# A change to a kernel

A Trainium2 kernel in raw Bass. Each change is traced through the code before it is run; then its result is given, and at the end why.

## The inputs

From the reference program:

~~~python
D_MODEL = 1024
BATCH = 1
SEQ = 256
DEPTH = 2
N_A_LAYERS = (DEPTH + 1) // 2
N_B_LAYERS = DEPTH // 2
DIFF_HEAD_DIM = 64
DIFF_V_DIM = 2 * DIFF_HEAD_DIM
DIFF_HEADS = D_MODEL // DIFF_V_DIM
MOBA_HEAD_DIM = 64
MOBA_HEADS = D_MODEL // MOBA_HEAD_DIM
MOBA_BLOCK = 256
MOBA_TOPK = 3
D_FF = 4 * D_MODEL
REL_BUCKETS = 32
REL_MAX_DIST = 128
REL_HEADS = 2 * DIFF_HEADS
Q_BLOCK = 128
DEEPNORM_ALPHA = (2 * DEPTH) ** 0.25
DEEPNORM_BETA = (8 * DEPTH) ** -0.25
LN_EPS = 1e-5
N_MIXERS = 2
N_HEADS = 16
HEAD_DIM = 64
ATTN_WIDTH = N_HEADS * HEAD_DIM
NSA_KV_GROUPS = 4
NSA_Q_PER_GROUP = N_HEADS // NSA_KV_GROUPS
CMP_BLOCK = 32
CMP_STRIDE = 16
CMP_HIDDEN = 2 * HEAD_DIM
SLC_BLOCK = 64
SLC_TOPK = 16
WINDOW = 512
FORCE_SCORE = 1.0e4
NSA_IN_COLS = ATTN_WIDTH + 6 * NSA_KV_GROUPS * HEAD_DIM + 3 * N_HEADS
FOX_IN_COLS = 3 * ATTN_WIDTH + N_HEADS
FOX_F_BIAS_INIT = 3.0
ROPE_THETA = 10000.0
PEER_HEADS = 8
PEER_N_KEYS = 128
PEER_N_EXPERTS = PEER_N_KEYS * PEER_N_KEYS
def setup_inputs(seed=0):
    out = dict(first_inputs(seed))
    for name, value in second_inputs(seed + 1).items():
        if name != "x":
            out[name + "_2"] = value
    return out
def setup_inputs(seed=0):
    import zlib
    import numpy as np
    out = dict(_drawn_inputs(seed))
    spreads = {}
    factors = {'lam_a': 8.0,
     'subln_a': 8.0,
     'l0_attn_norm_2': 6.565,
     'l0_cmp_pe_k_2': 8.0,
     'l0_cmp_pe_v_2': 8.0,
     'l0_ffn_norm_2': 8.0,
     'l0_peer_wq_2': 3.946,
     'l0_peer_keys_2': 3.954,
     'l0_peer_u_2': 4.386,
     'l0_peer_v_2': 3.958,
     'l1_attn_norm_2': 6.081,
     'l1_f_bias_2': 4.15,
     'l1_ffn_norm_2': 8.0,
     'l1_peer_wq_2': 4.276,
     'l1_peer_keys_2': 4.287,
     'l1_peer_u_2': 4.701,
     'l1_peer_v_2': 4.228,
     'final_norm_2': 2.791}
    for name, (base, spread) in spreads.items():
        noise = np.random.default_rng([zlib.crc32(name.encode()), seed]).standard_normal(out[name].shape)
        drawn = base * np.exp(spread * noise) if base else spread * noise
        out[name] = __import__('jax').numpy.asarray(drawn.astype(out[name].dtype))
    for name, factor in factors.items():
        out[name] = (out[name] * factor).astype(out[name].dtype)
    return out
~~~

## The kernel

This version passes the check below. Parts that the changes do not touch are left out, as marked.

~~~python
from contextlib import ExitStack
import math
import numpy as np
import concourse.bass as bass
from concourse import mybir
F32 = mybir.dt.float32
F32R = mybir.dt.float32r
U32 = mybir.dt.uint32
ALU = mybir.AluOpType
ACT = mybir.ActivationFunctionType
AX = mybir.AxisListType
P = 128
# ... lines 13 to 17 left out
NC = 512
PANEL = KT * NC
HD = 64
HEADS = 16
PAIRS = HEADS // 2
ALPHA = (2 * 2) ** 0.25
LN_EPS = 1e-5
RMS_EPS = 1e-6
LAM_INIT = 0.8 - 0.6 * math.exp(0.0)
NEG = -1.0e30
LOWEST = -3.0e38
SCALE = HD ** -0.5
BUCKETS, MAX_DIST = 32, 128
GROUPS, PER_GROUP = 4, 4
CMP_BLOCK, CMP_STRIDE = 32, 16
N_CMP = (SEQ - CMP_BLOCK) // CMP_STRIDE + 1
CW = 16
CMP_KT = CMP_BLOCK * HD // P
P_HEADS, N_KEYS, TOPK = 8, 128, 16
SLOTS = P_HEADS * TOPK
RING = 8
S_COLS = P + SEQ
MLP_CH = D_FF // NC
PCOLS = 3 * D
LINE = 384
SEQUENCE = (["in0"] * 6 + ["out0"] * 2 + ["mlp0"] * 16 + ["in1"] * 6 + ["out1"] * 2 + ["mlp1"] * 16
            + ["nsa"] * 5)
N_PANELS = len(SEQUENCE)
FIRST = {name: SEQUENCE.index(name) for name in SEQUENCE}
CMP, NSA_OUT, WQ0, FOX, WQ1 = (N_PANELS + n for n in (0, 4, 6, 10, 18))
SLICE = 4
TICKS = SLOTS // SLICE
WINDOWS = [(layer, t) for layer in range(2) for t in range(TILES)]
BATCH = 4
BATCHES = HEADS // BATCH
FRONT_BANKS, SHADOW_BANKS = range(2, 8), range(2, 6)
def in_batch(kind, t, b):
# ... lines 55 to 73 stand in the diff
        names = in_batch("S", t, i) if i < NSA_BATCHES else []
        names = names + ([f"O{i - 2}"] if i >= 2 else [])
        names = names + (in_batch("P", t, i - 1) if 1 <= i <= NSA_BATCHES else [])
        plan.append((6 + i, names))
    return plan + [(16, ["o0", "o1"]), (17, ["u0"]), (18, ["u1"])]
def fox_plan(t):
    plan = [(2, ["x0", "x1"]), (3, ["f", "q0"]), (4, ["q1", "Q0"]), (5, ["c", "k0", "Q1"]),
            (6, ["k1", "K0"]), (7, ["v0", "K1"]), (8, ["v1"])]
    for i in range(BATCHES + 2):
        names = in_batch("S", t, i) if i < BATCHES else []
        names = names + ([f"O{i - 2}"] if i >= 2 else [])
        names = names + (in_batch("P", t, i - 1) if 1 <= i <= BATCHES else [])
        plan.append((9 + i, names))
    return plan + [(15, ["o0", "o1"]), (16, ["u0"]), (17, ["u1"])]
def added_late(plan):
    return sorted([(tick + 1 + (name[0] in "fu"), name) for tick, names in plan for name in names], key=lambda m: m[0])
LATE_ROUTE = [(20, ["y0", "y1"]), (21, ["w0"]), (22, ["W0", "w1", "s0"]), (23, ["W1", "w2", "s1"]),
              (24, ["W2", "w3", "s2"]), (25, ["W3"]), (26, ["s3"])]
STAGES = [("middle", -20, list(enumerate(MIDDLE))),
          ("route00", -1, [(0, ["y0", "y1", "i0", "j0", "t0", "i1", "j1", "t1", "w1", "w2", "W1", "s1", "w3", "W2", "s2", "W3", "s3"])]),
          ("nsa1", 0, nsa_plan(1)), ("route01", 1, LATE_ROUTE),
          ("fox0", TICKS, fox_plan(0)), ("route10", TICKS, LATE_ROUTE),
          ("fox1", 2 * TICKS, fox_plan(1)), ("route11", 2 * TICKS, LATE_ROUTE)]
ORDER = [(stage, name) for stage, _, plan in STAGES for _, names in plan for name in names if name[0] != "!"]
NUMBER = {key: n for n, key in enumerate(ORDER)}
N_MIDDLE = sum(key[0] == "middle" for key in ORDER)
BANK = [FRONT_BANKS[n % len(FRONT_BANKS)] if n < N_MIDDLE else SHADOW_BANKS[n % len(SHADOW_BANKS)]
        for n in range(len(ORDER))]
def held_before(n, bank):
    return max((m for m in range(n) if BANK[m] == bank), default=None)
def by_dve(key):
    return key[1][0] in ("TGCceSOu" if key[0] == "middle" else "fSOu")
EMPTIED = {key: sum(by_dve(k) == by_dve(key) for k in ORDER[:n + 1]) for n, key in enumerate(ORDER)}
WEIGHTS = {"w": 0, "i": 0, "q": 0, "k": 2, "v": 4, "u": 6}
IN_ROWS = [("route00", name) for name in ("i0", "w2", "w3")]
USES = [(key, part) for key in ORDER if key[1][0] in "wqkvuH" and key not in IN_ROWS
        for part in range(2 if key[1][0] == "H" else 1)]
SOFTENED = [(stage, int(name[1])) for stage, name in ORDER if name[0] == "O"]
NORM_NUMBER = {("nsa", 0): 1, ("nsa", 1): 2, ("fox", 0): 3, ("ffn1", 0): 4, ("fox", 1): 5, ("ffn1", 1): 6}
def panel_source(key, part=0):
    stage, name = key
    if name[0] == "H":
        return CMP + 2 * int(name[1]) + part
    if stage in ("middle", "nsa1"):
# ... lines 118 to 166 left out
def shape_constants():
# ... lines 168 to 185 left out
    tok = np.arange(SEQ).reshape(TILES, P).T
# ... lines 187 to 203 left out
GAIN_ROWS = [(0, 2), (2, 2), (4, 2), (6, 2), (8, 1), (9, 1), (10, 1), (11, 1), (12, 1)]
# ... lines 205 to 228 left out
def build(nc, x, panels, gains, consts, line_consts, rel_bias, lam, subln, small, fbias, keys, u0, v0, u1, v1, out,
# ... lines 230 to 232 left out
    with ExitStack() as ctx:
        def sb(name, shape, dt=F32):
            return ctx.enter_context(nc.sbuf_tensor(name, shape, dt))
        def sem(name):
            return ctx.enter_context(nc.semaphore(name))
# ... lines 238 to 248 left out
        gates = sb("gates", [P, TILES, 3 * HEADS])
# ... lines 250 to 308 left out
        S = [z(2, S_COLS) for _ in range(2)]
# ... lines 310 to 316 left out
        blk = [z(CMP_KT, 2, CW) for _ in range(4)]
# ... lines 318 to 388 left out
        in_rows_landed = [sem(f"panel_in_rows{n}_landed") for n in range(len(IN_ROWS))]
# ... lines 390 to 394 left out
        xt_done = sem("xt_done")
        lambda_ready = sem("lambda_ready")
        xt_hi = sem("xt_hi")
        xt_ready = sem("xt_ready")
        normed = sem("normed")
        squares_ready = sem("squares_ready")
        head_sums = sem("head_sums")
        root_ready = sem("root_ready")
        hi_ready = sem("hi_ready")
        lo_ready = sem("lo_ready")
        hidt_hi = sem("hidt_hi")
        proj_ready = sem("proj_ready")
        proj_read = sem("proj_read")
        small_done = sem("small_done")
        staged = sem("staged")
        qk_done = sem("qk_done")
        qk_ready = sem("qk_ready")
        s_done = sem("s_done")
        s_read = sem("s_read")
        max_ready = sem("max_ready")
        p_ready = sem("p_ready")
        pt_done = sem("pt_done")
        pt_ready = sem("pt_ready")
        o_done = sem("o_done")
        o_read = sem("o_read")
        up_done = sem("up_done")
        hid_ready = sem("hid_ready")
        hidt_done = sem("hidt_done")
        hidt_ready = sem("hidt_ready")
        down_done = sem("down_done")
        roped = sem("roped")
        twinned = sem("twinned")
        gate_logits = sem("gate_logits")
# ... lines 428 to 433 stand in the diff
        bank_filled = sem("bank_filled")
        act_emptied = sem("act_emptied")
        dve_emptied = sem("dve_emptied")
        xn_ready = sem("xn_ready")
        folded = sem("folded")
        gate_in = sem("gate_in")
        gate_log = sem("gate_log")
        logf_ready = sem("logf_ready")
        peak_ready = sem("peak_ready")
        soft_ready = sem("soft_ready")
        gates_ready = sem("gates_ready")
        final_ready = sem("final_ready")
        u_landed = [sem(f"u_landed{s}") for s in range(RING)]
        v_landed = [sem(f"v_landed{s}") for s in range(WIDE)]
        u_used = sem("u_used")
        v_used = sem("v_used")
        last_weights_ready = sem("last_weights_ready")
        routed = sem("routed")
        logits_ready = sem("logits_ready")
        exps_ready = sem("exps_ready")
        diag_ready = sem("diag_ready")
        waits_passed = sem("waits_passed")
        PRIMED = [qk_done, s_done, s_read, pt_done, o_done, o_read, pt_ready, qk_ready]
        AHEAD = 2
        class Phases:
            def __init__(self, eng):
                self.eng, self.n = eng, 0
            def __call__(self):
                self.n += 1
                self.eng.drain().then_inc(phase_end, 1)
                self.eng.wait_ge(phase_end, 4 * self.n)
        def apart(eng, *waits):
            for s, value in waits:
# ... lines 467 to 483 left out
        def block_of(key):
            return 0 if key[0] in ("middle", "fox0") else 1, int(key[1][1]), 2
# ... lines 486 to 499 left out
        def emptied(eng, key):
            eng.wait_ge(dve_emptied if by_dve(key) else act_emptied, EMPTIED[key])
        block = ctx.enter_context(nc.Block())
        @block.sync
        def _(sp):
            def load_tokens(t):
                sp.dma_start(h[:, t, :], x[t * P:(t + 1) * P, :]).then_inc(tokens_landed[t], 16)
            def load(n, half, slot):
                at = slice(half * PANEL // 2, (half + 1) * PANEL // 2)
                sp.dma_start(ring[:, slot, at], panels[n, :, at]).then_inc(landed[slot][half], 16)
            sp.dma_start(ident, consts[:, 0:P]).then_inc(ident_landed, 16)
            load_tokens(0)
            load(0, 0, 0)
            load_tokens(1)
            load(0, 1, 0)
            for dst, src in ((cst[:, P:], consts[:, P:]), (xn[:, 0, 0:2 * LINE], line_consts), (rb[:, :], rel_bias),
                             (lam_row[:, :], bass.AP(lam.tensor, 0, [[0, P], [1, 4 * HD]]))):
                sp.dma_start(dst, src).then_inc(consts_landed, 16)
            for half in range(2):
                load(1, half, 1)
            pairs = N_PANELS // 2
            with sp.Fori(1, pairs) as i:
                for s in range(2):
                    for half in range(2):
                        sp.wait_ge(panel_used, i * 4 + (2 * s - 3 + half))
                        load(i * 2 + s, half, s)
            for n in range(2 * pairs, N_PANELS):
                for half in range(2):
                    sp.wait_ge(panel_used, 2 * n - 3 + half)
                    load(n, half, n % 2)
            def load_in_rows(n):
                sp.dma_start(in_rows[n], panels[panel_source(IN_ROWS[n])]).then_inc(in_rows_landed[n], 16)
            for i, (key, part) in enumerate(USES):
                n = N_PANELS + i
                if i < 2:
                    sp.wait_ge(panel_used, 2 * (n - 1))
# ... lines 536 to 547 stand in the diff
            sp.wait_ge(out_landed, 16 * TILES)
        @block.tensor
        def _(pe):
            phase = Phases(pe)
            mm, tr = nc.tensor.matmul, nc.tensor.transpose
            def transposed(turn, t):
                src = {"h": h, "xn": xn, "o": o}[TURNED[turn]]
                if turn == 0:
                    pe.wait_ge(tokens_landed[t], 16)
                    pe.wait_ge(ident_landed, 16)
                for kt in range(KT):
                    if NORMED[turn] and kt % 4 == 0:
                        pe.wait_ge(normed, 2 * TILES * sum(n is not None for n in NORMED[:turn]) + 2 * t + kt // 4 + 1)
                    at = (kt % 4) * P
                    last = tr(ps[:, 4 + 2 * t + kt // 4, at:at + P], src[:, t, kt * P:(kt + 1) * P], ident)
                    if kt % 4 == 3:
                        last.then_inc(xt_done, 1)
            def turned(t, k):
                if k % 4 == 0:
                    pe.wait_ge(xt_ready, 2 * TILES * turns + 2 * t + k // 4 + 1)
            def idle(n, to=7):
                for _ in range(n):
                    mm(ps[:, to, :], zero[:, :], const("upto"), start=True, stop=True)
            def second_tile():
                if NORMED[turns]:
                    idle(4 if TURNED[turns] == "xn" else 2)
                transposed(turns, 1)
            def three(out, lhs, rhs, start, stop):
                (a, b), (c, d) = lhs, rhs
                mm(out, b, c, start=start, stop=False)
                mm(out, a, d, start=False, stop=False)
                return mm(out, a, c, start=False, stop=stop)
            def tokens(k, t):
# ... lines 581 to 782 left out
            def bank(key):
                last = held_before(NUMBER[key], BANK[NUMBER[key]])
                if last is not None:
                    emptied(pe, ORDER[last])
                return shadow_bank(key)
            def late_panel(key, part=0):
                if key in IN_ROWS:
                    pe.wait_ge(in_rows_landed[IN_ROWS.index(key)], 16)
                    return in_rows[IN_ROWS.index(key)]
                n = N_PANELS + USES.index((key, part))
# ... lines 793 to 812 left out
            def turn_projected(key, blocks):
                emptied(pe, (key[0], key[1].lower()))
# ... lines 815 to 823 left out
            def route(stage, layer, t, begin, plan):
                for tick, names in plan:
                    yield begin + tick
                    for name in names:
# ... lines 828 to 833 left out
                        elif name[0] == "i":
                            emptied(pe, (stage, "y1"))
# ... lines 836 to 840 left out
                        elif name[0] == "j":
                            b = int(name[1])
                            emptied(pe, (stage, f"i{b}"))
# ... lines 844 to 847 left out
                        elif name[0] == "w":
                            emptied(pe, (stage, "y1"))
                            project_late(key)
                        elif name[0] == "W":
                            i = int(name[1])
                            turn_projected(key, wqT[:, 4 * i:4 * i + 4, :])
                        else:
                            i, blocks, turned = int(name[1]), *((2, "j") if name[0] == "t" else (4, "W"))
                            emptied(pe, (stage, f"{turned}{i}"))
                            pe.wait_ge(keys_landed, 16 * (layer + 1))
                            to = bank(key)
                            for j in range(blocks):
                                last = mm(to[:, j * P:(j + 1) * P], wqT[:, blocks * i + j, :], keysT[:, blocks * i + j, :],
                                          start=True, stop=True)
                            last.then_inc(bank_filled, 1)
            def turn_shares(key):
                t, i, depth = block_of(key)
                pe.wait_ge(soft_ready, softened(key))
                to, at = bank(key), BATCH * P * "ab".index(key[1][2])
                for j in range(BATCH):
                    last = tr(to[:, j * P:(j + 1) * P], soft_of(key)[:, at + j * P:at + (j + 1) * P], ident)
                last.then_inc(bank_filled, 1)
            def weigh(key, values):
                t, i, depth = block_of(key)
                emptied(pe, (key[0], in_batch("P", t, i)[-1]))
                to = bank(key)
                for j in range(BATCH):
                    for kb in range(t + 1):
                        last = mm(to[:, j * HD:(j + 1) * HD], soft_turned(key)[:, j * (t + 1) + kb, :], values[j][kb],
                                  start=kb == 0, stop=kb == t)
                last.then_inc(bank_filled, 1)
            def nsa_batch(key):
                t, i, depth = block_of(key)
# ... lines 881 to 887 stand in the diff
                        last = mm(to[:, j * keys_of:(j + 1) * keys_of], turned_q[t][own, g * BATCH // 2 + j, :],
                                  turned_k[own, source, g, 0:keys_of], start=True, stop=True)
                    last.then_inc(bank_filled, 1)
                elif kind == "P":
                    turn_shares(key)
                else:
                    at = KV_AT + (3 + 2 * source) * GROUPS * HD + g * HD
                    kept = PCOLS - (2 - source) * GROUPS * HD + g * HD
                    if t == 1:
                        pe.wait_ge(v_kept, 1)
                    weigh(key, [[pj[:, 0, at:at + HD], pj[:, 0, kept:kept + HD]][:t + 1]] * BATCH)
            def nsa_out(key):
                t = block_of(key)[0]
                if key[1][0] == "o":
                    emptied(pe, (key[0], f"O{NSA_BATCHES - 1}"))
                    turn_half(key, gathered_mix[t])
                else:
                    emptied(pe, (key[0], "o1"))
                    project_late(key)
            def turn_four(key, sources):
                to = bank(key)
                for j, a in enumerate(sources):
                    last = tr(to[:, j * P:(j + 1) * P], a, ident)
                last.then_inc(bank_filled, 1)
            def middle(stage, begin, plan):
                pe.wait_ge(proj_read, 2 * AHEAD + 2 * done)
                for tick, names in plan:
                    yield begin + tick
                    for name in names:
                        key, kind, i = (stage, name), name[0], int(name[1]) if name[1].isdigit() else 0
                        idle(BETWEEN.get(name, 0), 0)
                        if NUMBER.get(key) == 2:
                            pe.wait_ge(gate_exps_ready, 1)
                        if kind in "AB":
                            t = "AB".index(kind)
                            pe.wait_ge(roped, 2 * i + t + 1)
                            turn_four(key, [pj[:, t, (4 * i + j) * P:(4 * i + j + 1) * P] for j in range(4)])
                        elif kind in "DE":
                            n = 4 + 2 * "DE".index(kind) + i
                            pe.wait_ge(twinned, n + 1)
                            turn_four(key, [twin[n][:, g, :] for g in range(GROUPS)])
                        elif kind == "T":
                            pe.wait_ge(twinned, i // 2 * 2 + 2)
                            turn_four(key, [twin[i // 2 * 2 + t][:, i % 2 * 2 + g, :] for g in range(2) for t in range(TILES)])
                        elif kind == "H":
                            w = [late_panel(key, part) for part in range(2)]
                            for part in range(2):
                                emptied(pe, (stage, f"T{2 * i + part}"))
                            to = bank(key)
                            for a in range(CMP_KT):
                                for g in range(GROUPS):
                                    at = (g % 2 * CMP_KT + a) * P
                                    last = mm(to[g * 2 * CW:(g + 1) * 2 * CW, 0:P], blk[2 * i + g // 2][:, a],
                                              w[g // 2][:, at:at + P], start=a == 0, stop=a == CMP_KT - 1)
                            last.then_inc(bank_filled, 1)
                        elif kind == "G":
                            emptied(pe, (stage, f"H{i}"))
                            tr(bank(key)[:, 0:P], hid_act[i], ident).then_inc(bank_filled, 1)
                        elif kind == "C":
                            emptied(pe, (stage, f"G{i}"))
# ... lines 948 to 956 left out
                        elif kind == "c":
                            emptied(pe, (stage, "B1"))
                            emptied(pe, (stage, "C0"))
# ... lines 960 to 969 left out
                        elif kind == "e":
                            emptied(pe, (stage, "X0"))
                            emptied(pe, (stage, "C1"))
# ... lines 973 to 993 left out
            def fox(stage, t, begin, plan):
                for tick, names in plan:
                    yield begin + tick
                    for name in names:
# ... lines 998 to 1001 left out
                        elif kind == "f":
                            emptied(pe, (stage, "x1"))
# ... lines 1004 to 1022 left out
                        elif kind == "S":
                            emptied(pe, (stage, "K1"))
# ... lines 1025 to 1031 left out
                        elif kind == "o":
                            emptied(pe, (stage, f"O{BATCHES - 1}"))
                            turn_half(key, mix)
                        else:
                            emptied(pe, (stage, "o1"))
                            project_late(key)
            def beside():
                for stage, begin, plan in STAGES:
                    if stage == "middle":
                        yield from middle(stage, begin, plan)
# ... lines 1042 to 1078 left out
        def _(act):
            phase = Phases(act)
            copy, f = nc.scalar.copy, nc.scalar.activation
            def load_gain(norm):
                row, rows = GAIN_ROWS[norm]
                src = bass.AP(gains.tensor, row * D, [[0, P], [1, rows * D]])
# ... lines 1085 to 1314 left out
            def soft_exps(stage, i):
# ... lines 1316 to 1318 left out
                if i >= 2:
                    emptied(act, (stage, f"O{i - 2}"))
# ... lines 1321 to 1325 left out
            def middle(stage, begin, plan):
                yield begin
                act.wait_ge(gate_logits, 1)
                f(gates[:, :, :], ps[:, 4:6, 0:3 * HEADS], ACT.Exp, scale=-1.0).then_inc(gate_exps_ready, 1)
                for tick, names in plan:
                    yield begin + tick
                    for name in names:
# ... lines 1333 to 1335 left out
                        elif kind in "DE":
                            copy_bank(key, turned_k[:, "DE".index(kind), :, i * P:(i + 1) * P], fours(key))
# ... lines 1338 to 1350 left out
                        elif name[:2] == "!E":
# ... lines 1352 to 1401 left out
            def beside():
                return merged([middle(stage, begin, plan) if stage == "middle" else
# ... lines 1404 to 1458 left out
        def _(dve):
            phase = Phases(dve)
            v = nc.vector
            def inverse_roots(at, n):
# ... lines 1463 to 1466 left out
                v.reciprocal(y, r)
# ... lines 1468 to 1472 left out
                v.tensor_scalar(r, r, -0.5, 1.5, ALU.mult, ALU.add)
# ... lines 1474 to 1476 left out
            def residual(source, t, n):
                if source == "proj":
# ... lines 1479 to 1482 left out
                b = pj[:, t, n * NC:(n + 1) * NC] if source == "proj" else ps[:, 2 * t + n, :]
                v.scalar_tensor_tensor(out=a, in0=a, scalar=ALPHA, in1=b, op0=ALU.mult, op1=ALU.add)
                dve.drain()
                v.bn_stats(bstat[:, t, n, :], a)
            def variance(t):
# ... lines 1488 to 1490 left out
                v.tensor_scalar(stat[:, 16 + t:17 + t], stat[:, 49 + 2 * t:50 + 2 * t], LN_EPS, None, ALU.add)\
# ... lines 1492 to 1494 left out
            def normalize(t, norm, kinds):
# ... lines 1496 to 1500 left out
                for half in range(2):
                    at = slice(half * NC, (half + 1) * NC)
                    last = v.scalar_tensor_tensor(out=h[:, t, at], in0=h[:, t, at], scalar=stat[:, t:t + 1], in1=b[:, at],
                                                  op0=ALU.mult, op1=ALU.add)
# ... lines 1505 to 1509 left out
                v.tensor_tensor_reduce(out=o[:, t, :], in0=h[:, t, :], in1=h[:, t, :], scale=1.0, scalar=0.0,
                                       op0=ALU.mult, op1=ALU.add, accum_out=stat[:, t:t + 1])
                dve.drain()
                v.tensor_scalar(stat[:, 16 + t:17 + t], stat[:, t:t + 1], 1.0 / D, RMS_EPS, ALU.mult, ALU.add)\
# ... lines 1514 to 1527 left out
            def attend(call):
                base, kind = PAIRS * call, KIND[call]
                def soften(i, u, at=2):
                    p = i * 2 + (base + u)
                    apart(dve, (pt_done, p + (AHEAD - 1)), (s_done, p + (AHEAD + 1)))
                    v.scalar_tensor_tensor(out=S[u], in0=ps[:, at:at + 2, 0:S_COLS], scalar=SCALE,
                                           in1=bias[:, bass.ds(i * 4 + 2 * u, 2), :], op0=ALU.mult, op1=ALU.add)\
# ... lines 1535 to 1539 left out
                def finish(i, u):
                    p = i * 2 + (base + u)
                    dve.wait_ge(o_done, p + (AHEAD + 1))
                    v.reciprocal(fac[u][:, :], sums[u][:, :])
# ... lines 1544 to 1549 left out
                    if kind == "diff":
# ... lines 1551 to 1554 left out
                        v.tensor_tensor(o[:, :, bass.ds(at, P)], over(otmp[u], [[P, TILES], [1, P]]),
                                        over(otmp[u][:, 2 * P:4 * P], [[P, TILES], [1, P]]), ALU.add).then_inc(o_read, 1)
# ... lines 1557 to 1559 left out
                        for t in range(TILES):
                            a = o[:, t, at:at + P]
                            v.tensor_tensor_reduce(out=otmp[u][:, t * P:(t + 1) * P], in0=a, in1=a, scale=1.0, scalar=0.0,
                                                   op0=ALU.mult, op1=ALU.add,
# ... lines 1564 to 1608 left out
            def dense(name, done):
                if WIDTH[name] == 2:
                    return
                if name == "in0":
                    dve.wait_ge(consts_landed, 16 * 4)
                    for k in range(2):
                        a = lam_row[:, 2 * k * HD:(2 * k + 1) * HD]
                        last = v.tensor_tensor_reduce(out=a, in0=a, in1=lam_row[:, (2 * k + 1) * HD:(2 * k + 2) * HD],
                                                      scale=1.0, scalar=0.0, op0=ALU.mult, op1=ALU.add,
# ... lines 1618 to 1620 left out
                if name == "in0":
                    dve.wait_ge(line_done, 1)
                    v.tensor_tensor(lines, ps[0:HEADS, 4, 0:LINE], linemask, ALU.add).then_inc(lines_ready, 1)
# ... lines 1624 to 1662 left out
            def rotate(t, at, heads):
# ... lines 1664 to 1674 left out
                v.tensor_tensor(every(pj[:, t, at:], HD), every(rot[0], HD), every(rot[1], HD), ALU.add).then_inc(roped, 1)
                dve.drain()
            def rank_head(head, scores):
# ... lines 1678 to 1687 left out
                v.tensor_tensor(cd, over(kv, [[1, TOPK], [0, TOPK]]), over(kv[:, 1, :], [[0, TOPK], [1, TOPK]]), ALU.add)
# ... lines 1689 to 1704 left out
            def choose(t, first_head, last_head):
# ... lines 1706 to 1713 left out
                for c in range(2):
# ... lines 1715 to 1722 left out
                    v.tensor_reduce(pick[:, c, at], eq_at, AX.X, ALU.add)
                    dve.drain()
                v.scalar_tensor_tensor(out=experts[:, t, at], in0=pick[:, 0, at], scalar=float(N_KEYS),
                                       in1=pick[:, 1, at], op0=ALU.mult, op1=ALU.add).then_inc(routed, 1)
# ... lines 1727 to 1731 left out
            def gate_norm(window, piece):
                t, (lo, hi) = window % TILES, CHOSEN[window][piece]
                dve.wait_ge(exps_ready, pieces_before(window) + piece + 1)
                v.tensor_reduce(pos_f[:, 0, lo:hi], best[:, lo:hi], AX.X, ALU.add)
                dve.drain()
                v.reciprocal(pos_f[:, 1, lo:hi], pos_f[:, 0, lo:hi])
# ... lines 1738 to 1741 left out
            def expert_dots(tick):
                t = tick // TICKS % TILES
                if tick == 0:
                    for b in (6, 7):
                        emptied(dve, ORDER[held_before(len(ORDER), b)])
# ... lines 1747 to 1751 left out
                for n in range(tick * SLICE, (tick + 1) * SLICE):
                    s, slot = n % RING, n % SLOTS
                    dve.wait_ge(u_landed[s], 16 * (n // RING + 1))
                    row = over(urow[s], [[NC, 2], [1, NC]])
                    v.tensor_tensor_reduce(out=row, in0=row, in1=dotted, scale=1.0, scalar=0.0,
                                           op0=ALU.mult, op1=ALU.add, accum_out=hdot[:, t, slot:slot + 1])\
                        .then_inc(u_used, 1)
            def sum_row(n):
# ... lines 1760 to 1763 left out
                v.scalar_tensor_tensor(out=a, in0=vrow[v_place(n)], scalar=wslot[:, weight:weight + 1], in1=a,
                                       op0=ALU.mult, op1=ALU.add)
            def fold(window):
# ... lines 1767 to 1769 left out
                v.tensor_tensor(a, ps[:, 0:2, :], a, ALU.add).then_inc(folded, 1)
                dve.drain()
            def norm_late(t, g, to_sem):
                v.tensor_tensor_reduce(out=mix, in0=h[:, t, :], in1=h[:, t, :], scale=1.0, scalar=0.0,
                                       op0=ALU.mult, op1=ALU.add, accum_out=stat[:, 0:1])
                dve.drain()
                v.tensor_scalar(stat[:, 16:17], stat[:, 0:1], 1.0 / D, RMS_EPS, ALU.mult, ALU.add)\
# ... lines 1777 to 1785 left out
            def route(stage, layer, t, begin, plan):
                window = TILES * layer + t
                for head in range(P_HEADS):
                    yield ranked_at(stage, begin, head)
                    emptied(dve, (stage, f"t{head}" if stage == "route00" and head < 2 else f"s{head // 2}"))
# ... lines 1791 to 1798 left out
            def soften(key):
# ... lines 1800 to 1806 left out
                v.scalar_tensor_tensor(out=a, in0=over(shadow_bank(key), [[keys_of, heads], [1, keys_of]]),
                                       scalar=SCALE,
                                       in1=over(const("causal")[:, t * P:], [[0, heads], [1, keys_of]]),
                                       op0=ALU.mult, op1=ALU.add).then_inc(dve_emptied, 1)
# ... lines 1811 to 1814 left out
            def add_batch(key):
                t, i, depth = block_of(key)
                source, g = divmod(i, GROUPS)
                share, at = shares[i % 2], g * BATCH * HD
                filled(dve, key)
                v.reciprocal(share[:, :], totals[i % 2][:, :])
                dve.drain()
                gate_at = (1 + source) * HEADS + g * BATCH
                v.tensor_tensor(share[:, :], share[:, :], gates[:, t, gate_at:gate_at + BATCH], ALU.mult)
                dve.drain()
                acc = gathered_mix[t][:, at:at + BATCH * HD]
                if t == 0 and source == 0:
                    v.tensor_tensor(over(acc, [[HD, BATCH], [1, HD]]), over(shadow_bank(key), [[HD, BATCH], [1, HD]]),
                                    over(share[:, :], [[1, BATCH], [0, HD]]), ALU.mult).then_inc(dve_emptied, 1)
                    return
                for j in range(BATCH):
                    own = slice(j * HD, (j + 1) * HD)
                    last = v.scalar_tensor_tensor(out=acc[:, own], in0=shadow_bank(key)[:, own], scalar=share[:, j:j + 1],
                                                  in1=acc[:, own], op0=ALU.mult, op1=ALU.add)
                last.then_inc(dve_emptied, 1)
            def add_out(key):
                t, i, depth = block_of(key)
                filled(dve, key)
                a = h[:, t, i * NC:(i + 1) * NC]
                v.tensor_tensor(a, shadow_bank(key), a, ALU.add).then_inc(dve_emptied, 1)
            def cmp_start():
                v.tensor_reduce(zf[:, 0], cmp_s, AX.X, ALU.max)
                dve.drain()
                v.tensor_tensor(cmp_s, cmp_s, over(zf[:, 0], [[HEADS, TILES], [1, HEADS], [0, CW]]), ALU.subtract)\
                    .then_inc(cmp_logits, 1)
            def cmp_shares():
                dve.wait_ge(cmp_exps, 1)
                for t in range(TILES):
                    a = cmp_s[:, t]
                    v.tensor_tensor(a, a, over(const("cmask")[:, t * CW:(t + 1) * CW], [[0, HEADS], [1, CW]]), ALU.mult)
                dve.drain()
                v.tensor_reduce(zf[:, 0], cmp_s, AX.X, ALU.add)
                dve.drain()
                v.tensor_scalar(zf[:, 0], zf[:, 0], 1e-30, None, ALU.max)
                dve.drain()
                v.reciprocal(zf[:, 1], zf[:, 0])
                dve.drain()
                v.tensor_tensor(zf[:, 0], zf[:, 1], gates[:, :, 0:HEADS], ALU.mult)
                dve.drain()
                v.tensor_tensor(cmp_s, cmp_s, over(zf[:, 0], [[HEADS, TILES], [1, HEADS], [0, CW]]), ALU.mult)\
# ... lines 1860 to 1879 stand in the diff
                                last = v.tensor_tensor(over(blk[i][own], [[CW, 2], [2 * CW, CMP_KT], [1, N_CMP]]),
                                                       over(shadow_bank(key)[own, half:], [[SEQ, 2], [2, CMP_KT], [CMP_STRIDE, N_CMP]]),
                                                       over(sw("pe")[own, 2 * i * CMP_KT:], [[CMP_KT, 2], [1, CMP_KT], [0, N_CMP]]),
                                                       ALU.add)
                            last.then_inc(dve_emptied, 1)
                        elif kind == "G":
                            filled(dve, key)
                            last = v.tensor_copy(over(hidT[:, GROUPS * i, :], [[2 * CW, 2], [CW, 2], [1, N_CMP]]),
                                                 over(shadow_bank(key), [[4 * CW, 2], [3 * CW, 2], [1, N_CMP]]))
                            if i == 1:
                                dve.drain()
                                last = v.tensor_copy(hv.rearrange("p g (a b) -> p g a b", a=8),
                                                     over(hidT[:, GROUPS, :], [[CW, GROUPS], [0, 8], [1, CW]]))
                            last.then_inc(dve_emptied, 1)
                        elif name == "C0":
                            filled(dve, key)
                            for m in range(2):
                                own = slice(m * HD, (m + 1) * HD)
                                last = v.tensor_copy(kcT[own, :, m, :], shadow_bank(key)[own, 0:GROUPS * CW]
                                                     .rearrange("p (a b) -> p a b", a=GROUPS))
                            last.then_inc(dve_emptied, 1)
                        elif name == "C1":
                            filled(dve, key)
                            for g in range(GROUPS):
                                c, k = g // 2, (g % 2) * PER_GROUP
                                last = v.tensor_tensor(bd[:, c, k:k + PER_GROUP, :],
                                                       over(shadow_bank(key)[:, g * HD:], [[0, PER_GROUP], [1, HD]]),
                                                       over(const("bdmask")[:, k:k + PER_GROUP], [[1, PER_GROUP], [0, HD]]),
                                                       ALU.mult)
                            last.then_inc(dve_emptied, 1)
                        elif kind == "c":
                            filled(dve, key)
                            for t in range(TILES):
                                last = v.scalar_tensor_tensor(
# ... lines 1914 to 1916 left out
                                    op0=ALU.mult, op1=ALU.add)
# ... lines 1918 to 1923 left out
                        elif kind == "e":
                            filled(dve, key)
                            a = gathered_mix[i // 2][:, i % 2 * NC:(i % 2 + 1) * NC]
                            if i // 2 == 0:
                                dve.drain()
                                v.tensor_tensor(a, shadow_bank(key), a, ALU.add).then_inc(dve_emptied, 1)
# ... lines 1930 to 1952 left out
            def fox(stage, t, begin, plan):
# ... lines 1954 to 1956 left out
                for tick, name in added_late(plan):
                    yield begin + tick
                    for name in (name,):
                        key, kind, i = (stage, name), name[0], int(name[1]) if len(name) > 1 else 0
                        if kind == "f":
                            a, b = zf[:, 0, t, :], zf[:, 1, t, :]
                            filled(dve, key)
                            v.tensor_tensor(a, shadow_bank(key)[:, 0:HEADS], fb_row[:, :], ALU.add).then_inc(dve_emptied, 1)
# ... lines 1965 to 1977 left out
                        elif kind == "O":
                            filled(dve, key)
                            v.reciprocal(shares[i % 2][:, :], totals[i % 2][:, :])
# ... lines 1981 to 1993 left out
            def beside():
                return merged([middle(stage, begin, plan) if stage == "middle" else
# ... lines 1996 to 2000 left out
            for (step, arg), meets in zip(SCHEDULE, MEETS):
# ... lines 2002 to 2010 left out
                elif step == "lambda":
# ... lines 2012 to 2014 left out
                    v.tensor_scalar(stat[:, 62:63], stat[:, 62:63], -LAM_INIT, None, ALU.add)
# ... lines 2016 to 2018 left out
                elif step == "heads":
                    dve.drain()
                    dve.wait_ge(head_sums, PAIRS - 2)
                    v.tensor_scalar(stat[:, 16:32], stat[:, 0:16], 1.0 / (2 * HD), LN_EPS, ALU.mult, ALU.add)\
# ... lines 2023 to 2057 left out
        def _(pool):
# ... lines 2059 to 2070 left out
            def gather_u(n):
                if n < len(WINDOWS) * SLOTS:
# ... lines 2073 to 2080 left out
                    g.indirect_dma_start(out=urow[s], out_offset=None, in_=(u0, u1)[layer],
                                         in_offset=bass.IndirectOffsetOnAxis(ap=experts[:, t, slot:slot + 1], axis=0))\
                        .then_inc(u_landed[s], 16)
            def gather_v(n):
                if n >= 0:
                    layer, t = WINDOWS[n // SLOTS]
                    s, slot = v_place(n), n % SLOTS
                    if n in (0, RING // 2):
                        filled(pool, IN_ROWS[1 + n // (RING // 2)])
                    elif v_before(n) is None:
                        filled(pool, ("route11", "w3"))
                    elif n >= RING:
                        pool.wait_ge(v_used, v_before(n) + 1)
                    g.indirect_dma_start(out=vrow[s], out_offset=None, in_=(v0, v1)[layer],
                                         in_offset=bass.IndirectOffsetOnAxis(ap=experts[:, t, slot:slot + 1], axis=0))\
                        .then_inc(v_landed[s], 16)
            for (step, arg), meets in zip(SCHEDULE, MEETS):
                if step == "attend":
                    stage_pairs(arg)
                elif step == "dense" and arg == "in0":
                    for slot in range(2):
                        pool.wait_ge(landed[slot][1], 16)
                    pool.wait_ge(lines_ready, 1)
                    pool.dma_start(line_dram, lines).then_inc(lines_out, 16)
                    pool.wait_ge(lines_out, 16)
                    pool.dma_start(lines_dram.rearrange("p h l -> p (h l)"),
                                   bass.AP(line_dram.tensor, 0, [[0, P], [1, HEADS * LINE]])).then_inc(lines_out, 16)
                    pool.wait_ge(lines_out, 32)
                    later = bass.AP(lines_dram.tensor, P - 1, [[HEADS * LINE - 1, P], [LINE, HEADS], [1, SEQ]])
                    early = bass.AP(lines_dram.tensor, 2 * P - 1, [[HEADS * LINE - 1, P], [LINE, HEADS], [1, P]])
                    pool.dma_start(bias[:, :, P:S_COLS], later).then_inc(lines_in, 16)
                    pool.dma_start(bias[:, :, 0:P], early).then_inc(lines_in, 16)
                    pool.dma_start(smallw[:, :], small).then_inc(loaded, 16)
                    for dst, src, n in ((subln_row, subln, 2 * HD), (fb_row, fbias, HEADS)):
                        pool.dma_start(dst[:, :], bass.AP(src.tensor, 0, [[0, P], [1, n]])).then_inc(loaded, 16)
                    pool.wait_ge(lines_in, 32)
# ... lines 2117 to 2122 stand in the diff
                if n == 7:
                    filled(pool, ("middle", "T3"))
                g.tensor_copy(twin[n].rearrange("p g (a b) -> p g a b", a=2),
                              over(pj[:, t, KV_AT + piece * GROUPS * HD:], [[HD, GROUPS], [0, 2], [1, HD]]))\
                    .then_inc(twinned, 1)
            pool.wait_ge(proj_read, 2 * AHEAD + 2 * sum(WIDTH.values()))
            g.tensor_copy(kept_v, over(pj[:, 1, KV_AT + 3 * GROUPS * HD:], [[2 * GROUPS * HD, 2], [1, GROUPS * HD]]))\
                .then_inc(v_kept, 1)
            for n in range(-SLICE, len(WINDOWS) * SLOTS):
                gather_u(n + SLICE)
                gather_v(n)
def kernel(**inputs):
    import concourse.bacc as bacc
    from concourse.bass_utils import run_bass_kernel_spmd
    a = {k: np.ascontiguousarray(np.asarray(v)) for k, v in inputs.items()}
    def panels_of(w, step=NC):
        r, c = w.shape
        return w.reshape(r // P, P, c // step, step).transpose(2, 1, 0, 3).reshape(c // step, P, -1)
    def down_of(w):
        return w.reshape(MLP_CH, 4, P, D).transpose(0, 2, 1, 3).reshape(MLP_CH, P, -1)
    def cmp_of(w):
        w = w.reshape(2, 2, CMP_KT, P, P)
        return w.transpose(0, 3, 1, 2, 4).reshape(2, P, -1)
    parts = []
    for layer in range(2):
        if layer == 0:
            parts += [panels_of(a["w_in_a"][0]), panels_of(a["w_out_a"][0])]
        else:
            parts += [panels_of(a["w_q_b"][0]), panels_of(a["w_kv_shared"]), panels_of(a["w_out_b"][0])]
        up, down = panels_of(a["w_up"][layer]), down_of(a["w_down"][layer])
        order = [up[0:1]]
        for j in range(MLP_CH):
            order += [up[j + 1:j + 2], down[j:j + 1]]
# ... lines 2156 to 2176 left out
    arrays = {
# ... lines 2178 to 2180 left out
        "u0": a["l0_peer_u_2"], "v0": a["l0_peer_v_2"], "u1": a["l1_peer_u_2"], "v1": a["l1_peer_v_2"],
# ... lines 2182 to 2190 left out
~~~

## The check

Each version is built for the chip and then run in the instruction-level simulator with its race detector on. The run must end, and the outputs must be finite and agree with the reference within bounds. A version can fail by a data race, a semaphore race, a deadlock, NaN or inf, wrong values, a read of memory that it has not written, or a refusal by the build. The simulator fills memory that was never written with NaN and refuses most reads of bytes that still belong to an earlier tile.

## Change 1, to the kernel above

~~~diff
--- before.py
+++ after.py
@@ -55,19 +55,17 @@
     return [f"{kind}{b}{x}" for x in ("ab" if kind == "S" else ("a", "ab")[t])]
 SOURCES = ("selected", "window")
 NSA_BATCHES = len(SOURCES) * GROUPS
-MIDDLE = [["A0", "A1", "T0", "T1"],
-          ["T2", "T3", "D0", "E0"],
-          ["H0", "S0a", "S0b", "!E0"],
-          ["S1a", "S1b", "P0a", "!E1", "B0", "B1"],
-          ["G0", "S2a", "S2b", "P1a", "O0", "!E2", "C0"],
-          ["H1", "S3a", "S3b", "P2a", "O1", "!E3"],
-          ["c0", "S4a", "S4b", "P3a", "O2", "!m", "!E4", "!x", "G1"],
-          ["S5a", "S5b", "P4a", "O3", "!n", "!E5", "C1"],
-          ["S6a", "S6b", "P5a", "O4", "!E6", "X0"],
-          ["S7a", "S7b", "P6a", "O5", "!E7", "e0", "e1"],
-          ["P7a", "O6"], ["O7"],
-          ["o0", "o1"], ["u0", "u1", "!r"], ["e2", "e3", "D1", "E1"]]
-BETWEEN = {"c0": 1, "S4a": 1, "P3a": 1, "S5a": 1, "P4a": 1, "P5a": 1, "S6a": 1, "S7a": 1, "P6a": 3, "P7a": 1, "o0": 2, "u0": 1}
+MIDDLE = [["T0", "A0", "D0", "B0", "S0a", "A1", "S0b", "E0"],
+          ["S1a", "T1", "!E0", "!E1", "S1b", "S2a", "T2", "S2b"],
+          ["P0a", "H0", "!g", "P1a", "O0", "!E2", "S3a", "B1"],
+          ["S3b", "G0", "O1", "S4a", "P2a", "S4b", "C0", "O2"],
+          ["!E3", "P3a", "S5a", "T3", "S5b", "!E4", "O3", "S6a"],
+          ["P4a", "S6b", "c0", "!m", "!E5", "P5a", "O4", "!E6"],
+          ["S7a", "S7b", "O5", "!x", "H1", "!n", "P6a", "!E7"],
+          ["G1", "O6", "X0", "P7a", "C1", "O7", "e0", "e1"],
+          ["o0", "o1", "u0", "u1", "!r"],
+          ["e2", "e3", "D1", "E1"]]
+BETWEEN = {"S0a": 1, "P0a": 2, "o0": 2, "u0": 1}
 def nsa_plan(t):
     plan = []
     for i in range(NSA_BATCHES + 2):
@@ -428,6 +426,7 @@
         xt_all_ready = sem("xt_all_ready")
         gate_exps_ready = sem("gate_exps_ready")
         v_kept = sem("v_kept")
+        blocks_cleared = sem("blocks_cleared")
         cmp_logits = sem("cmp_logits")
         cmp_exps = sem("cmp_exps")
         cmp_ready = sem("cmp_ready")
@@ -536,12 +535,10 @@
                 else:
                     filled(sp, USES[i - 2][0])
                 sp.dma_start(ring[:, n % 2, :], panels[panel_source(key, part)]).then_inc(landed[n % 2][0], 16)
-                if (key, part) == (("middle", "H1"), 1):
-                    load_in_rows(1)
-                    load_in_rows(2)
-                elif key == ("middle", "u1"):
+                if key == ("middle", "u1"):
                     filled(sp, ("middle", "C1"))
-                    load_in_rows(0)
+                    for row in range(len(IN_ROWS)):
+                        load_in_rows(row)
             for t in range(TILES):
                 sp.wait_ge(final_ready, t + 1)
                 sp.dma_start(out[t * P:(t + 1) * P, :], xn[:, t, :]).then_inc(out_landed, 16)
@@ -881,7 +878,9 @@
                 source, g = divmod(i, GROUPS)
                 kind = key[1][0]
                 if kind == "S":
-                    emptied(pe, ("middle", f"E{t}"))
+                    if t == 0:
+                        emptied(pe, ("middle", f"A{g // 2}"))
+                    emptied(pe, ("middle", "DE"[source] + str(t) if t == 0 else "E1"))
                     m, keys_of, to = "ab".index(key[1][2]), (t + 1) * P, bank(key)
                     own = slice(m * HD, (m + 1) * HD)
                     for j in range(BATCH // 2):
@@ -1860,20 +1859,20 @@
                     .then_inc(cmp_ready, 1)
             def middle(stage, begin, plan):
                 yield begin
-                for a in blk:
-                    v.memset(a, 0.0)
                 v.memset(hidT, 0.0)
                 v.memset(kcT, 0.0)
-                dve.wait_ge(gate_exps_ready, 1)
-                v.tensor_scalar(gates[:, :, :], gates[:, :, :], 1.0, None, ALU.add)
-                dve.drain()
-                v.reciprocal(gates[:, :, :], gates[:, :, :])
-                dve.drain()
                 for tick, names in plan:
                     yield begin + tick
                     for name in names:
                         key, kind, i = (stage, name), name[0], int(name[1]) if name[1].isdigit() else 0
-                        if kind == "T":
+                        if name == "!g":
+                            dve.wait_ge(gate_exps_ready, 1)
+                            v.tensor_scalar(gates[:, :, :], gates[:, :, :], 1.0, None, ALU.add)
+                            dve.drain()
+                            v.reciprocal(gates[:, :, :], gates[:, :, :])
+                            dve.drain()
+                        elif kind == "T":
+                            dve.wait_ge(blocks_cleared, len(blk))
                             filled(dve, key)
                             for half in range(2):
                                 own = slice(half * HD, (half + 1) * HD)
@@ -2117,6 +2116,8 @@
                     pool.wait_ge(loaded, 16 * 3)
                 if meets:
                     phase()
+            for a in blk:
+                g.memset(a, 0.0).then_inc(blocks_cleared, 1)
             for n in range(8):
                 piece, t = (0, 1, 2, 4)[n // 2], n % 2
                 pool.wait_ge(roped, {0: 5 + t, 1: 6, 2: 7 + t, 3: 9 + t}[n // 2])
~~~

### Trace

1. The hunks in order.
 - MIDDLE is reordered, "!g" is a new name, and BETWEEN shrinks. This alters NUMBER, BANK (2..7) and EMPTIED for every middle key.
 - A new semaphore `blocks_cleared`.
 - SP: all three in-row loads go after `u1` and `filled(sp, ("middle", "C1"))`.
 - PE `nsa_batch`, kind "S": the wait on `E{t}` becomes waits on `A{g//2}` and `D0`/`E0` for t == 0, and `E1` for t == 1.
 - DVE `middle`: the `blk` memsets are gone, the gate arithmetic moves to "!g", and "T" waits on `blocks_cleared`.
 - Pool: memsets of the four `blk`, each with an increment.

2. Count of the keys. New rows without "!" hold 8, 6, 6, 8, 6, 5, 5, 8, 4, 4, which is 60. The old rows hold 4, 4, 3, 5, 6, 5, 6, 5, 5, 6, 2, 1, 4, 4, also 60. N_MIDDLE and the later banks keep their values. The new numbers include T0 0, A0 1, D0 2, B0 3, S0a 4, E0 7, S2a 11, P0a 14, O0 17, S4a 23, P2a 24, T3 30, H1 42, X0 46, P7a 47, C1 48, O7 49, e0 50, e1 51, o0 52, o1 53, u0 54.

3. Gate banks. ACT reads `ps[:, 4:6, ...]`, and PE holds with `if NUMBER.get(key) == 2: pe.wait_ge(gate_exps_ready, 1)`. Number 2 is now D0 in bank 4, and B0 in bank 5 follows it on PE. Banks 2 and 3 are used before that, so the wait still covers both.

4. "!g". Its first reader is `add_batch` for O0, which multiplies by `gates[...]`. "!g" stands before O0 in the third row, and DVE walks the plan in row order. `cmp_shares` reads the gates later still. Inside "!g" a drain follows each step. The order holds.

5. The S waits. For t = 0, g = 0 or 1 reads `turned_q[0]` chunks 0..3, which A0 fills, and g = 2 or 3 reads chunks 4..7, from A1. Source 0 reads `turned_k[:, 0]` from D0, and source 1 reads `turned_k[:, 1]` from E0. The names match `"DE"[source] + str(t)`. For nsa1, E1 is the last ACT copy of these operands, so its count takes in B0, B1, D1 and D0. No gap there.

6. The cleared blocks. Can DVE write `blk` before the zeros land? `dve.wait_ge(blocks_cleared, len(blk))` asks for 4, and four increments exist, each attached to a memset. GpSimd may write SBUF. PE reads `blk` only after `emptied(pe, (stage, f"T{...}"))`. Whether Pool clears bytes that another engine still uses in the last dense step depends on the left-out layout around `z`; this stays open.

7. In-rows. Rows 1 and 2 used to load after H0 was filled; now they wait for C1 (48), which is later than T3 (30) and H1 (42). The consumers wait on `in_rows_landed`, and the route00 uses come after the middle in ORDER. SP reaches u1 after `filled` of H1. No cycle appears.

8. Slots and deadlock. `bank` waits for the holder six numbers earlier: P0a (14) on S1a (8), O0 (17) on S2a (11), P2a (24) on S3a (18). ACT's !E2 waits for O0 emptied, and PE's O0 needs P0a emptied, which ACT does before !E2. Pool's `n == 7` waits for T3, while E1, the only reader of `twin[7]`, is the last middle key. The printed waits form no cycle.

9. Soft buffers. The exponents and `block_of` use depth 2, so S2 and P0 probably share a buffer. S2a (11) is now issued before P0a (14), S4a (23) before P2a (24), and S6a (33) before P4a (34). In the old order every P(i-2) preceded S(i) on PE, so `filled` on S(i) would also have ordered them. Lines 1800 to 1806 of `soften` may hold an explicit wait; they are left out, so this remains a possible race only.

10. Turned shares. P(i) needs O(i-2) done if the depth is 2: P2a 24 after O0 17, P4a 34 after O2 27, P5a 37 after O3 32, P6a 43 after O4 38, P7a 47 after O5 41. All hold.

11. The compressed branch. c0 waits for B1 (19) and C0 (26), both earlier. "!m", "!x", "!n" and X0 keep their relative order, and e0 waits for X0 and C1. Each link stands.

12. The output turn. DVE's "e" step does `a = gathered_mix[i // 2][...]` and `v.tensor_tensor(a, shadow_bank(key), a, ALU.add)`, so e0 and e1 write both halves of `gathered_mix[0]`. PE then reads that buffer: `emptied(pe, (key[0], f"O{NSA_BATCHES - 1}"))`, then `turn_half(key, gathered_mix[t])`. Does the wait on O7 cover e0 and e1? In the old plan e0 and e1 stood in the S7a row, before O6 and O7. `EMPTIED[O7]` counts all DVE-emptied keys up to O7, and "e" is in "TGCceSOu", so both were counted. In the new row `"C1", "O7", "e0", "e1"` they come after O7, so the count for O7 is two short of e1's.

13. Could another wait close it? `bank(o0)` waits for the holder numbered 46, X0, and `bank(o1)` for 47, P7a. Both are emptied by ACT and say nothing of DVE's adds for e0 and e1. `idle(2)` before o0 is only matmuls into bank 0. The wait `emptied(pe, (key[0], "o1"))` belongs to u0, after the reads. The diff adds nothing to `nsa_out`. PE finishing e1's matmuls does not mean that DVE has added them. The Trainium skill's overview says that engines run in parallel and synchronize only through semaphores, so o0's transposes may read `gathered_mix[0]` before or during the adds. The bodies of `turn_half` and the middle dispatch are left out, but the old plan needed no further wait there.

14. Weighing. The unordered pair of DVE's e0/e1 writes and PE's o0/o1 reads of `gathered_mix[0]` follows from printed lines on every schedule. The soft-buffer pair of step 9, if real, comes earlier and is of the same kind. Wrong values could follow, but the race detector should stop first. The forecast is a data race.

Verdict before the run: it fails with a data race (chance of passing: 10 in 100).

### Result

The version failed with a data race.

~~~text
RaceCondition: Single-core race (core 0)
READ(o) without proper synchronization with prior op WRITE(o) which is DVE instruction #674, but this READ is only synchronized with DVE instructions through #673.
Prior Instruction I-11073 : DVE TensorTensor out=[dt.float32@o_set:[[2048, 128], [1, 512]]] in=[dt.float32@ps_set+2048:[[4096, 128], [1, 512]], dt.float32@o_set:[[2048, 128], [1, 512]]] op=AluOpType.add  update:S[dve_emptied]++1
Current Instruction I-3061 :  PE Matmult wait:S[act_emptied]>=16 out=[dt.float32@ps_set+3072:[[4096, 128], [1, 128]]] in=[dt.float32@cst_set:[[1368, 128], [1, 128]], dt.float32@o_set:[[2048, 128], [1, 128]]] start_tensor_calc=True stop_tensor_calc=True is_transpose=True tile_size=(128, 128) tile_position=(0, 0) 
~~~

## Trying a fix

Step 12 holds: DVE #674 is e0's add from bank 4 (ps+2048) into `gathered_mix[0]`; PE's read is o0's first transpose, bank 6 (ps+3072). `act_emptied` 16 is X0's count. The repair must make t == 0 wait for e1, which counts O7 too.

~~~diff
--- before.py
+++ after.py
@@ -899,5 +899,5 @@
                 t = block_of(key)[0]
                 if key[1][0] == "o":
-                    emptied(pe, (key[0], f"O{NSA_BATCHES - 1}"))
+                    emptied(pe, (key[0], "e1" if t == 0 else f"O{NSA_BATCHES - 1}"))
                     turn_half(key, gathered_mix[t])
                 else:
~~~

In the middle stage e1 (51) is the last DVE-emptied key before o0 (52), so its count covers O7, e0 and e1. DVE needs only the fills of e0 and e1, which PE issues earlier, so no cycle arises. nsa1 keeps its O7 wait. Banks and counts stay as they are. The remaining risk is a later fault that this one hid, such as the moved in-row loads; the soft buffers of step 9 lie mostly before the reported point. Chance of passing: 85 in 100.

The patched version passed the check.

The run confirms that a DVE wait reaching `e1` removes the race; the patched version was not run on a chip. The patch cures it. It asks slightly more order than needed if, as the left-out `turn_half` likely does, each `o` reads one half: `o0` then also waits for `e1`'s add and gives up that overlap. The reordered plan is kept whole. The other hunks passed together, none tested alone.

## Why change 1 failed

The deciding rule stands in the code's counting: `EMPTIED[key]` counts only the keys up to that one in plan order, so a wait on `O7` covers a DVE write into `gathered_mix[0]` only if its key stands at or before `O7`. The old plan had `e0` and `e1` before `O7`, so that wait covered both adds ahead of `o0` and `o1`. A chip could transpose a mix without the compressed branch (not run).

The trace in hindsight. Step 12 decided the case, and step 13 closed the escape through `bank(o0)`. Recounted: 60 keys in both plans, `X0` 46, `O7` 49, `e0` 50, `o0` 52, and old rows with `e0`, `e1` ahead of `O7`; all agree. Step 1 is false where it says that the numbers, banks and counts of every middle key change: the last eight, `o0`, `o1`, `u0`, `u1`, `e2`, `e3`, `D1` and `E1`, keep 52 to 59 and with them their banks and `EMPTIED` counts. Another slip stands in step 2: its list runs the old `o` and `u` rows together as 4, where they hold 2 and 2; the total of 60 is right.

Step 9 rested on left-out lines of `soften` and step 6 on the unseen layout around `z`. The patched version keeps both orders and passed, so the check sees no fault in either; that settles nothing about the chip. Step 13's remark on `turn_half` also rested on left-out lines, and the passing run agrees with it.

To carry over. When a schedule list is reordered and waits are cumulative counts up to a named key, check for each reader that every write it needs and that the wait is meant to cover still has its key at or before the named key and on the same counter. A write that falls after it needs another wait that covers it.
